# A change to a kernel

A Trainium2 kernel in Tile. Each change is traced through the code before it is run; then its result is given, and at the end why.

## The inputs

From the reference program:

~~~python
D_MODEL = 1024
BATCH = 1
SEQ = 512
DEPTH = 1
CHUNK = 64
EPS = 1e-6
HG_HEADS = 8
HG_DK = 128
HG_DV = D_MODEL // HG_HEADS
HG_WIDTH_K = HG_HEADS * HG_DK
HG_WIDTH_V = HG_HEADS * HG_DV
GDN_QK_HEADS = 8
GDN_V_HEADS = 16
GDN_DK = 128
GDN_DV = 128
GDN_WIDTH_K = GDN_QK_HEADS * GDN_DK
GDN_WIDTH_V = GDN_V_HEADS * GDN_DV
CONV_K = 4
D_FF = 2816
IN_SIZES = (HG_WIDTH_K, HG_WIDTH_K, HG_WIDTH_V, HG_WIDTH_V,
            GDN_WIDTH_K, GDN_WIDTH_K, GDN_WIDTH_V, GDN_V_HEADS, GDN_V_HEADS, GDN_WIDTH_V,
            D_MODEL, D_MODEL)
IN_WIDTH = sum(IN_SIZES)
kernel_name = "hgrn2_gdn_gated_macaron_block"
_drawn_inputs = setup_inputs
def setup_inputs(seed: int = 0) -> dict:
    key = jax.random.key(seed)
    ks = jax.random.split(key, 20)
    f32 = jnp.float32
    L = DEPTH
    def dense(k, shape):
        return jax.random.normal(k, shape, f32) * shape[-2] ** -0.5
    def gain(k, shape):
        return 1.0 + 0.05 * jax.random.normal(k, shape, f32)
    A = jax.random.uniform(ks[8], (L, GDN_V_HEADS), f32, 1.0, 16.0)
    dt = jnp.exp(jax.random.uniform(ks[9], (L, GDN_V_HEADS), f32, math.log(1e-3), math.log(1e-1)))
    dt_bias = dt + jnp.log(-jnp.expm1(-dt))
    return {
        "x": jax.random.normal(ks[0], (BATCH, SEQ, D_MODEL), f32),
        "ffn1_norm": gain(ks[1], (L, D_MODEL)),
        "ffn1_w_in": dense(ks[2], (L, D_MODEL, 2 * D_FF)),
        "ffn1_w_out": dense(ks[3], (L, D_FF, D_MODEL)),
        "mix_norm": gain(ks[4], (L, D_MODEL)),
        "w_in": dense(ks[5], (L, D_MODEL, IN_WIDTH)),
        "hgrn_lb_logits": 0.5 * jax.random.normal(ks[6], (L + 1, HG_WIDTH_K), f32),
        "hgrn_out_norm": gain(ks[7], (L, HG_DV)),
        "gdn_conv_w": 0.5 * jax.random.normal(ks[10], (L, CONV_K, 2 * GDN_WIDTH_K + GDN_WIDTH_V), f32),
        "gdn_a_log": jnp.log(A),
        "gdn_dt_bias": dt_bias,
        "gdn_out_norm": gain(ks[11], (L, GDN_DV)),
        "w_branch_hgrn": dense(ks[12], (L, HG_WIDTH_V, D_MODEL)),
        "w_branch_gdn": dense(ks[13], (L, GDN_WIDTH_V, D_MODEL)),
        "w_out": dense(ks[14], (L, D_MODEL, D_MODEL)),
        "ffn2_norm": gain(ks[15], (L, D_MODEL)),
        "ffn2_w_in": dense(ks[16], (L, D_MODEL, 2 * D_FF)),
        "ffn2_w_out": dense(ks[17], (L, D_FF, D_MODEL)),
        "final_norm": gain(ks[18], (D_MODEL,)),
    }
def setup_inputs(seed=0):
    import zlib
    import numpy as np
    out = dict(_drawn_inputs(seed))
    spreads = {}
    factors = {'hgrn_lb_logits': 3.155, 'hgrn_out_norm': 3.602, 'gdn_out_norm': 3.592, 'ffn2_norm': 3.122}
    for name, (base, spread) in spreads.items():
        noise = np.random.default_rng([zlib.crc32(name.encode()), seed]).standard_normal(out[name].shape)
        drawn = base * np.exp(spread * noise) if base else spread * noise
        out[name] = __import__('jax').numpy.asarray(drawn.astype(out[name].dtype))
    for name, factor in factors.items():
        out[name] = (out[name] * factor).astype(out[name].dtype)
    return out
~~~

## The kernel

This version passes the check below. Parts that the changes do not touch are left out, as marked.

~~~python
from contextlib import ExitStack, nullcontext
import numpy as np
import concourse.bass as bass
import concourse.tile as tile
from concourse import mybir
F32 = mybir.dt.float32
F32R = mybir.dt.float32r
I32 = mybir.dt.int32
AF = mybir.ActivationFunctionType
ALU = mybir.AluOpType
PSUM = bass.MemoryType.PSUM
DRAM = bass.MemoryType.DRAM
P = 128
T = 512
NT = T // P
D = 1024
KD = D // P
FF = 2816
KF = FF // P
EPS = 1e-6
HH = 8
QH = 8
VH = 16
C_F1, C_MX, C_F2, C_FN, C_HN, C_GN, C_LB, C_CV = 0, 8, 16, 24, 32, 33, 34, 50
# ... lines 25 to 33 stand in the diff
RW, SW, COMB, LEAD = 6, 4, 8, 9
FOLD1 = (0, 0, 0, 0, 1), (0, 0, 1)
FOLD2 = 0
ORDER = [*range(4, 19), 20, 21, 0, 1, 2, 3, 19]
# ... lines 38 to 45 stand in the diff
EASE = 2.5
LANES = {"a": 2, "b": 2, "d": 1, "e": 1}
WAIT = 4
# ... lines 49 to 52 left out
        self.left, self.at, self.idle, self.now = dict(places), {}, {}, 0.0
        self.busy, self.asked, self.cur, self.dense = [], [], None, False
    def start(self, rank, gen):
        th = type("Thread", (), {})()
        th.rank, th.gen, th.t = rank, gen, self.cur.t if self.cur else self.now
        self.resume(th)
    def fire(self, event):
        self.at[event] = self.cur.t
    def put(self, tag, n=1):
        self.left[tag] += n
    def resume(self, th):
        was, self.cur = self.cur, th
        th.want = next(th.gen, None)
# ... lines 66 to 112 left out
def body(tc, xT, cst, sqc, hmask, dta, w1o, w1a, w2a, wt, wn, wab, wbh, wbg, wo, w1b, w2b, yT, dbg=None):
    nc = tc.nc
    pe, act, dve, pool, sp = nc.tensor, nc.scalar, nc.vector, nc.gpsimd, nc.sync
    ctx = ExitStack()
    cp = ctx.enter_context(tc.tile_pool(name="cp", bufs=1))
    wp = ctx.enter_context(tc.tile_pool(name="wp", bufs=1))
    psd = ctx.enter_context(tc.tile_pool(name="psd", bufs=2, space=PSUM))
    psc = ctx.enter_context(tc.tile_pool(name="psc", bufs=1, space=PSUM))
    dr = ctx.enter_context(tc.tile_pool(name="dr", bufs=1, space=DRAM))
    cp.tile([P, 96], F32, name="edge")
    h = cp.tile([P, KD, T], F32, name="h")
    uh = cp.tile([P, KD, T], F32R, name="uh")
    ul = cp.tile([P, KD, T], F32R, name="ul")
    acc = cp.tile([P, T], F32, name="acc")
    rbc = cp.tile([P, T], F32, name="rbc")
    cs = cp.tile([P, 256], F32, name="cs")
    sq = cp.tile([P, 3, P], F32, name="sq")
    ident, tri, strict = sq[:, 0], sq[:, 1], sq[:, 2]
    hm = cp.tile([P, 5, 64], F32, name="hm")
    dtab = cp.tile([P, 32], F32, name="dtab")[:16, :2]
    ones = cp.tile([P, P], F32, name="ones")
    dve.memset(ones, 1.0)
    mhalf = cp.tile([P, 16], F32, name="mhalf")
    dve.memset(mhalf, -0.5)
    rcols = cp.tile([P, 16], F32, name="rcol")
    rcol, rhalf = rcols[:, 0:4], rcols[:, 8:12]
    taken = [0]
    def pair(lane=None):
# ... lines 141 to 146 left out
        raw = wp.tile([P, 512], F32, tag="raw", name="raw", bufs=RB)
# ... lines 148 to 153 left out
        pe.matmul(pt, ah, bh, start=first, stop=False)
        pe.matmul(pt, ah, bl, start=False, stop=False)
        pe.matmul(pt, al, bh, start=False, stop=last)
    def dense(src, nk, xs, m=P, n=T, lane=None):
        if lane is None:
            pt = psd.tile([P, T], F32, tag="mm", name="pmm")
# ... lines 160 to 187 left out
    def stats(pl, last):
        def sums():
            pt = psc.tile([P, T], F32, tag="pd", name="pst")
            for i in range(NT):
                c = slice(i * P, (i + 1) * P)
                pe.matmul(pt[:, i:i + 1], acc[:, c], ones[:, :1], start=True, stop=False)
                pe.matmul(pt[:, i:i + 1], last[:, c], ones[:, :1], start=False, stop=True)
            root(pl, pt[:, :4], rcol)
        def spread():
            pb = psc.tile([P, T], F32, tag="pd", name="pbc")
            for i in range(NT):
                pe.matmul(pb[:, i * P:(i + 1) * P], rcol[:, i:i + 1].to_broadcast([P, P]), ident,
                          start=True, stop=True)
            act.copy(rbc, pb)
        return sums, spread
# ... lines 203 to 208 left out
        def __init__(self, src, readers=1, fast=False):
            self.src, self.left, self.fast = src, readers, fast
    class Unit:
        def __init__(self, raws, operand, run, comb=None, drop=(), fold=None, lane=None):
            self.raws, self.operand, self.run, self.comb, self.drop, self.fold = raws, operand, run, comb, drop, fold
            self.lane = lane
    def plain(src, nk, xs, where, n=T, fold=False, roomy=lambda k: False):
        held = {}
        def unit(k):
            w_ = min(4, nk - k)
            raw = Raw(src[:, k * P:(k + w_) * P], fast=roomy(k))
            def run(hi, lo):
                if k == 0:
                    held["pt"] = where()
                for i in range(w_):
                    c = slice(i * P, (i + 1) * P)
                    mm3(held["pt"][:, :n], hi[:, c], lo[:, c], *xs(k + i), k + i == 0, k + i == nk - 1)
            return Unit([raw], lambda: raw.tile[:, :w_ * P], run, drop=(raw,), fold=raw.src if fold and k >= fold - 1 else None)
        return [unit(k) for k in range(0, nk, 4)], held
    def stream(units, fp, early, hooks, posts):
        waiting = [r for u in units for r in u.raws]
# ... lines 230 to 234 left out
        room = [99]
        def loads():
            while waiting and room[0]:
# ... lines 238 to 243 left out
                    wp.tile([P, T], F32, tag="raw", name="raw", bufs=RB)
                sp.dma_start(r.tile[:, :r.src.shape[-1]], r.src)
                n.append(waiting.pop(0))
                room[0] -= 1
        def ahead(t, most):
# ... lines 249 to 256 left out
            while combs[0] < min(t + COMB, len(units)) and not any(r in waiting for r in units[combs[0]].raws):
# ... lines 258 to 261 left out
            for l in (1, 0):
                for _ in range(most):
                    m = done[l]
                    i = lanes[l][m] if m < len(lanes[l]) else len(units)
                    if i >= min(t + LEAD, len(units)) or i >= combs[0] and units[i].fold is None or \
                            any(r in waiting for r in units[i].raws) or m >= WB // 2 and lanes[l][m - WB // 2] > t:
# ... lines 268 to 285 left out
        for t, u in enumerate(units):
            for f in hooks.get(t, ()):
                f()
            assert parts[t] and t not in fresh, t
            u.run(*parts[t][1:])
            for f in posts.get(t, ()):
# ... lines 292 to 299 stand in the diff
            def f():
                a, b = (z.tile if isinstance(z, Raw) else v[z] for z in (x, y))
                v[n] = fp.tile([P, T], F32, name="sw", bufs=SW)
                dve.tensor_tensor(v[n], a, b, op=op)
                for z in (x, y):
                    if isinstance(z, Raw):
                        z.left -= 1
            return f
        def prod(o, c, new=None):
            def run(hi, lo):
                if new:
                    v["pt"] = psc.tile([P, T], F32, tag="p" + new, name="px", bufs=LANES[new]) if new != "m" else \
                        psd.tile([P, T], F32, tag="mm", name="px")
                for i in range(4):
                    k = slice(i * P, (i + 1) * P)
                    mm3(v["pt"][:, one[c]], hi[:, k], lo[:, k], xo[o][0][:, i], xo[o][1][:, i], i == 0, i == 3)
            return run
        def sums(n, add, twice=False):
            t, pt = fp.tile([P, T], F32, name=n, bufs=2 if n == "fa" else 1), v["pt"]
            t2, p2, add = (x.rearrange("p (a t) -> p a t", t=256) for x in (t, pt, add))
            dve.tensor_tensor(t2, p2, add.to_broadcast([P, 2, 256]) if twice else add, op=ALU.add)
            return t
        def f0():
            v["p1"] = fp.tile([P, 256], F32, name="p1", bufs=2)
# ... lines 324 to 342 stand in the diff
        of = lambda n: lambda: v[n]
        s1, s2 = comb("s1", a21, a22, ALU.add), comb("s2", "s1", a11, ALU.subtract)
        return [
            Unit([a11, a21], raw(a11), prod(0, 0, "m"), drop=(a11,), fold=a11.src, lane=1),
            Unit([a22, a12], of("s2"), prod(2, 0, "a"), lane=0, comb=lambda: (s1(), s2())),
            Unit([], raw(a12), prod(3, 1), drop=(a12,), fold=a12.src, lane=1),
# ... lines 349 to 363 stand in the diff
        scaled = lambda k: lambda: dve.scalar_tensor_tensor(xn[:, k], h[:, k], cs[:, c0 + k:c0 + k + 1], rbc,
# ... lines 365 to 372 stand in the diff
    def ffn(w1, w2, c0, after, slow, lead=None, last=None):
        with tc.tile_pool(name="ff", bufs=1) as fp, \
                tc.manual_schedule(engines={x.engine for x in (pe, act, dve, pool, sp)}):
            room = lambda n, m, dt=F32: fp.tile([P, m, T], dt, tag="room" + n, name="room" + n)
            rooms = dict(a=room("a", 8), b=room("b", 9))
            xs = fp.tile([P, 28, T], F32R, name="xs")
            units, posts, hooks = [], {}, {}
            on = lambda t, f: posts.setdefault(t, []).append(f)
            mm = lambda: psd.tile([P, T], F32, tag="mm", name="pmm")
            lane = lambda x: lambda: psc.tile([P, T], F32, tag="p" + x, name="pmm", bufs=LANES[x])
            def gate(p, a, b, mul=dve):
                g = rooms["b"][:, p] if p < 9 else rooms["a"][:, p - 9] if p < 17 else \
                    fp.tile([P, T], F32, name="g", bufs=1)
                for x, y, c in zip(a, b, (slice(0, T),) if len(a) == 1 else (slice(0, 256), slice(256, 512))):
                    mul.tensor_tensor(g[:, c], x, y, op=ALU.mult)
                if p >= 17:
                    hi, lo = uh[:, 24 - p], ul[:, 24 - p]
                    act.copy(hi, g)
                    dve.tensor_tensor(lo, g, hi.bitcast(F32), op=ALU.subtract)
            def columns(pts, n, p, eng=dve, mul=dve):
                v = [None, None]
                def scale(i):
                    def f():
                        pt = pts[i]()
                        v[i] = fp.tile([P, T], F32, name=n[i], bufs=2 - i)
                        eng.tensor_tensor(v[i], pt, rbc, op=ALU.mult)
# ... lines 399 to 402 left out
            if lead is not None:
                pts, rest = opening(fp)
# ... lines 405 to 411 left out
            else:
                sums, spread = stats(fp, rbc)
                hooks[1], hooks[2] = [sums], [spread]
                start = 3
            for p in range(done, slow):
                us = []
                for n in range(2):
                    x, held = plain(w1[ORDER[p], n], KD, ux, lane("a" if lead is None else "b") if p == done and (lead is None or n == 0) else mm, fold=FOLD1[lead is None][p], roomy=lambda k: n if lead is not None or p else 0)
                    units += x
                    us.append((len(units) - 1, held))
                f = columns([lambda x=x: x["pt"] for _, x in us], ("fa", "uc"), p)
                on(max(us[0][0], start), f[0])
                on(us[1][0], f[1])
                on(us[1][0], f[2])
# ... lines 426 to 432 stand in the diff
            def part(p):
                def f():
                    if p == 9:
                        rb = room("b", 9, F32R)
                        freed.extend(rb[:, k] for k in range(9))
                    hi, lo = freed.pop(0), freed.pop(0)
                    g = rooms["b"][:, p] if p < 9 else rooms["a"][:, p - 9]
                    act.copy(hi, g)
                    dve.tensor_tensor(lo, g, hi.bitcast(F32), op=ALU.subtract)
                    go[ORDER[p]] = moved[ORDER[p]] = hi, lo
# ... lines 443 to 454 left out
            for d in range(KD if last is None else KD - 1):
                x, held = plain(w2[d], KF, lambda k, d=d: go[k] if d < 2 else moved[k], mm, fold=FOLD2 * (d == 0),
                                roomy=lambda k, d=d: d < 2 and k % 8 == 4)
                units += x
                def close(d=d, held=held):
                    dve.scalar_tensor_tensor(h[:, d], held["pt"], 0.5, h[:, d], op0=ALU.mult, op1=ALU.add)
                    after(d, fp)
                on(len(units) - 1, close)
                if d == 0 and last is None:
                    on(len(units) - 1, move)
# ... lines 465 to 470 stand in the diff
                sp.dma_start(spill[d], h[:, d])
            if c0 is not None:
                prep(d, c0)
            if defer and d == KD - 1:
                act.activation(rbc, h[:, d], AF.Square)
# ... lines 476 to 482 left out
                raws[kt] = wp.tile([P, 512], F32, tag="raw", name="raw", bufs=RB)
# ... lines 484 to 497 left out
        pts = [psd.tile([P, T], F32, tag="mm", name="pmm") for _ in range(2)]
        pts += [psc.tile([P, T], F32, tag="pa", name="pmm", bufs=LANES["a"]) for _ in range(2)]
# ... lines 500 to 524 left out
    def last(go, pl, units, on, hooks):
# ... lines 526 to 530 left out
        for q in range(2):
            c = slice(q * 256, q * 256 + 256)
            x, held = plain(w2b[KD - 1], KF, lambda k, c=c: [x[:, c] for x in go[k]],
                            lambda: psd.tile([P, T], F32, tag="mm", name="pmm"), 256)
# ... lines 535 to 537 left out
            def close(c=c, held=held, s=s):
                dve.scalar_tensor_tensor(h[:, KD - 1, c], held["pt"][:, :256], 0.5, h[:, KD - 1, c],
                                         op0=ALU.mult, op1=ALU.add)
                act.activation(s, h[:, KD - 1, c], AF.Square)
            def sums(q=q, s=s, r=r):
# ... lines 543 to 548 left out
            def scale(c=c, r=r):
                pb = psc.tile([P, T], F32, tag="pe", name="pbc", bufs=LANES["e"])
# ... lines 551 to 565 left out
            for i, f in enumerate((sums, scale)):
                if q:
                    on(len(units) - 1, f)
                else:
                    hooks.setdefault(len(units) + 2 + i, []).append(f)
    hd = dr.tile([KD, P, T], F32, name="hd")
# ... lines 572 to 577 stand in the diff
        sp.dma_start(dbg["h2"], h)
    ffn(w1b, w2b, C_F2, nextnorm(None), 3, last=last)
    ctx.close()
def mixer(tc, mp, e):
    nc = tc.nc
# ... lines 583 to 590 stand in the diff
    def v3(ap, a):
        return ap.rearrange("p (a b) -> p a b", a=a)
    def bc(ap, n):
        return ap.unsqueeze(2).to_broadcast([ap.shape[0], ap.shape[1], n])
# ... lines 595 to 597 left out
        def f(name, shape=(P, T), dt=F32):
            return mp.tile(list(shape), dt, tag=tag, name=name, bufs=bufs)
        return f
    op = [alloc(f"op{i}", 1) for i in range(8)]
    ta = alloc("ta", TA)
# ... lines 603 to 627 left out
    beta = nat[:, :, 32:48]
    gx = mp.tile([P, 5, NT, 16], F32, name="gx")
# ... lines 630 to 636 stand in the diff
    V = lambda n: ("use", "DVE", 0.21 + 0.001 * n)
    A = lambda n: ("use", "ACT", 0.2 + 0.0009 * n)
    T_ = lambda n: ("use", "PE", n)
    S = ("use", "SP", 0.4)
    taken = {}
    def place(tag, name, shape, n):
# ... lines 643 to 645 left out
        return places[tag](name, shape)
    def decays(pab):
        dt_b, a_log = dta[:, 0:1], dta[:, 1:2]
        ab = h[:64, 0]
        yield "use", "POOL", .6
# ... lines 651 to 664 stand in the diff
        yield V(512)
        dve.scalar_tensor_tensor(w[0], z2, -1.0, z2, op0=ALU.mult, op1=ALU.min)
        yield A(512)
# ... lines 668 to 719 left out
        yield S
        sp.dma_start(gtd, gt)
# ... lines 722 to 752 stand in the diff
        dve.tensor_scalar(f, fs, cf[:, 1, i:i + 1], cf[:, 0, i:i + 1], op0=ALU.mult, op1=ALU.add)
        tag = ("kn", "vb")[i % 2]
        yield "get", tag, 1
        yield V(512)
        ke = place(tag, "ke", (P, T), 4)
        dve.tensor_scalar(ke, fs, cf[:, 2, i:i + 1], cf[:, 1, i:i + 1], op0=ALU.mult, op1=ALU.add)
        hf[i] = f, ke
        D.put("ta")
# ... lines 761 to 767 stand in the diff
        yield "on", ("Q", i), ("F", i)
        qq, (f, ke) = hq[i], hf[i]
        tag_q, tag_k, ln_ = ("fs", "ut")[i % 2], ("kn", "vb")[i % 2], "ab"[i % 2]
# ... lines 771 to 774 left out
        q4 = qp.rearrange("p (c g b) -> p c g b", c=NT, b=2)
# ... lines 776 to 786 left out
        at = place("on", "ah", (P, NT, P), 8)
# ... lines 788 to 811 left out
        fl, held = f, "at"
# ... lines 813 to 907 left out
        ss, rho = tm("hss", (P, NT)), tm("hrho", (P, NT))
        on = place(tag_o, "hon", (P, NT, P), 4)
        for c in range(NT):
            yield A(300)
            act.activation(on[:, c], po[:, c * P:(c + 1) * P], AF.Square, accum_out=ss[:, c:c + 1])
        yield V(4)
        dve.tensor_scalar(rho, ss, 4.0 / P, 4.0 * EPS * 4.0 * P, op0=ALU.mult, op1=ALU.add)
        yield "lag", EASE
# ... lines 916 to 923 stand in the diff
                                     op0=ALU.mult, op1=ALU.mult)
        D.put("a")
# ... lines 926 to 929 left out
        pt = ps("pt")
# ... lines 931 to 936 left out
        act.activation(oh, pt, AF.Copy, scale=gn)
        yield V(560)
        dve.scalar_tensor_tensor(ol, pt, gn, oh.bitcast(F32), op0=ALU.mult, op1=ALU.subtract)
        D.put("d")
        D.put(tag_o)
        D.fire(("O", i))
    def h_pair(p_):
        yield "on", ("o", 2 * p_), ("o", 2 * p_ + 1)
        D.put("n2")
        D.put("gz")
# ... lines 947 to 956 stand in the diff
        y = ta("cy")
        act.activation(y, ci[:, :T], AF.Copy, scale=wc[0])
        for j in range(1, 4):
            yield V(550)
            dve.scalar_tensor_tensor(y, ci[:, j:j + T], wc[j], y, op0=ALU.mult, op1=ALU.add)
        yield A(512)
        th = ci[:, :T]
        act.activation(th, y, AF.Tanh, scale=0.5)
# ... lines 965 to 993 left out
        pt = ps("ptk", "e")
# ... lines 995 to 1010 left out
        sm = st["sm"] = places["sm"]("sm", (P, 8, 8))
# ... lines 1012 to 1093 left out
        vb = G["vb"][u % 3 * 2 + i]
        yield T_(Patient(.5))
        pt = ps("ptv", "e")
# ... lines 1097 to 1122 left out
        qs = e["acc"]
# ... lines 1124 to 1171 left out
    def g_rec(u, st):
        yield "on", ("I", u), ("W", u, 0), ("W", u, 1), ("N", u), *([("R", u - 2)] if u > 1 else []), \
            *(["more"] if u else [("x", 0), ("we", 0), ("w", 0)])
        kq, kn, at, ut, sm = (st[k] for k in ("kq", "kn", "at", "ut", "sm"))
        vb = G["vb"][u % 3 * 2:u % 3 * 2 + 2]
# ... lines 1177 to 1203 left out
        for c in range(NT):
            pk = None
            if c > 0:
# ... lines 1207 to 1215 left out
                xs = [x[:, :P], x[:, P:]]
            else:
                xs = [vb[0][:, c], vb[1][:, c]]
# ... lines 1219 to 1252 left out
                D.fire(("s", u, c))
        D.put("s")
        D.fire(("K", u))
# ... lines 1256 to 1263 stand in the diff
        pool.tensor_tensor(rho, rho, mhalf[:, :8], op=ALU.pow)
        yield "lag", EASE
        ons = []
# ... lines 1267 to 1273 left out
        for i in range(2):
# ... lines 1275 to 1296 left out
            D.start((6, u), keep(od[2 * u + i], og, "on", ("od", 2 * u + i)))
    def keep(to, tile_, tag, event=None):
        yield S
        sp.dma_start(to, tile_)
        yield "lag", LAG["out"]
# ... lines 1302 to 1333 stand in the diff
        g = ta("yh")
        act.copy(g, pt)
        D.put("mm")
        D.start((6, d), keep(md[d], g, "ta", ("y", d)))
    def gate(key, g, t, o):
# ... lines 1339 to 1345 stand in the diff
        D.put("mm")
        if t == 3:
            D.fire(key)
# ... lines 1349 to 1367 left out
    def two(*tags):
        return lambda: [places[t]("so" + t, dt=F32R) for t in tags]
    def one(tag):
        def make():
            ab = places[tag]("sop", (P, 2, T), F32R)
# ... lines 1373 to 1391 stand in the diff
        yield "on", ("wbg", d)
        yield *V(512), 1
        dve.scalar_tensor_tensor(g, g, 1.0, pts[d], op0=ALU.add, op1=ALU.mult)
        D.put("mm")
# ... lines 1396 to 1408 left out
    def closing():
        for d, q in wbgs:
# ... lines 1411 to 1414 left out
            for j in range(4):
# ... lines 1416 to 1418 left out
                if k == 0:
                    pts[d] = psd.tile([P, T], F32, tag="mm", name="pmm")
                c = slice(j * P, (j + 1) * P)
                mm3(pts[d], hi[:, c], lo[:, c], *so[k], k == 0, k == VH - 1)
            D.put("w")
            if q == 3:
# ... lines 1425 to 1431 stand in the diff
    hq, hf, hv_, hg_ = {}, {}, {}, {}
    pl = lambda n, shape: places[n]("g" + n, shape)
    ex = lambda i, *shape: op[i](f"x{i}", shape)
    tb, big, col = (P, NT, P), (P, 2, NT, P), (P, 256)
    def claim(name, tag, n, shape, zero=False):
# ... lines 1437 to 1448 left out
    def second():
# ... lines 1450 to 1454 left out
    def more():
# ... lines 1456 to 1466 left out
        pool.memset(G["ut2"], 0.0)
        D.fire(("ut", 2))
        e_ = ex(7, P, 4, 256)
        for i, n in enumerate(("x", "we", "w")):
            G[n].append(e_[:, i])
# ... lines 1472 to 1485 stand in the diff
        for x in todo:
# ... lines 1487 to 1493 stand in the diff
            if k == "F" and i > 5:
                need = need + [("o", i - 6)]
# ... lines 1496 to 1505 stand in the diff
                yield "use", "SP", 0.5
                x = choose()
            line.append(x)
            D.fire(("f", x))
            D.fire(("line", len(line)))
            for q, src in enumerate(weights(*x)):
# ... lines 1512 to 1514 left out
                raw = wp.tile([P, 512], F32, tag="raw", name="raw", bufs=RB)
# ... lines 1516 to 1518 left out
        for d, q in wbgs:
            yield "get", "raw", 1
            yield S
            raw = wp.tile([P, 512], F32, tag="raw", name="raw", bufs=RB)
# ... lines 1523 to 1528 left out
    def maker(key, raw):
# ... lines 1530 to 1553 left out
        act.copy(hi, raw)
        yield V(512)
        dve.tensor_tensor(lo, raw, hi.bitcast(F32), op=ALU.subtract)
        D.put("raw")
        made[key] = hi, lo
# ... lines 1559 to 1565 stand in the diff
                yield "get", "n2", 1
                hv_[i] = place("n2", "v", (P, NT, 256), 4)
                yield "get", "gz", 1
                hg_[i] = place("gz", "hg", (P, NT, 256), 4)
# ... lines 1570 to 1576 left out
                            pt = psd.tile([P, T], F32, tag="mm", name="pnat")
# ... lines 1578 to 1590 left out
                        pt = psd.tile([P, T], F32, tag="mm", name="pmm")
# ... lines 1592 to 1599 left out
            for q in range(2):
                yield "on", ("slab", (x, q))
                hi, lo = made[x, q]
                for j in range(4):
# ... lines 1604 to 1608 left out
                        pt = psd.tile([P, T], F32, tag="mm", name="pmm")
                    a, b = o_h[kt] if k == "y" else ux(kt)
                    c = slice(j * P, (j + 1) * P)
                    mm3(pt, hi[:, c], lo[:, c], a, b, kt == 0, kt == KD - 1)
                D.put("w")
            if k in "qkv":
                out = G["vb"][i // 2 % 3 * 2 + i % 2].rearrange("p c b -> p (c b)") if k == "v" else \
# ... lines 1616 to 1657 stand in the diff
        D.start((2, i), h_head(i))
    for i in range(4):
        D.start((2, i), h_pair(i))
    for name, tag, n, shape in (("kn", "kn", 3, tb), ("qm", "qm", 2, tb), ("n2", "n2", 2, big),
                                ("gz", "gz", 2, (P, NT, 256)), ("at", "at", 4, tb), ("vb", "vb", 4, tb),
                                ("m", "fs", 1, (P, 32, 32)), ("t0", "ft", 1, (P, 32, 8)), ("t12", "ln", 1, (P, 2, 32, 8)), ("x", "x", 1, col),
                                ("we", "we", 1, col), ("w", "w", 1, col)):
        D.start((6, 0), claim(name, tag, n, shape))
    D.start((6, 0), claim("ut", "ut", 1, (P, 8, P), True))
    D.start((6, 0), claim("t64", "t64", 2, (P, 4, 64), True))
# ... lines 1668 to 1673 stand in the diff
        D.start((4, u, 3), g_w(u, 1, st[u]))
        D.start((3, u), g_inv(u, st[u]))
        D.start((2, u), g_rec(u, st[u]))
    homes = [([("E", 7)], "gb", two("gb", "gb")), ([("R", 4)], None, two("at", "at")),
             ([("N", 7)], None, two("gm", "qm")), ([("R", 5)], None, two("at", "at")), ([("I", 6)], None, one("n2")),
# ... lines 1679 to 1681 left out
    for k, (wait, get, make) in enumerate(homes):
# ... lines 1683 to 1685 left out
    with tc.manual_schedule(engines={x.engine for x in (pe, act, dve, pool, sp)}):
# ... lines 1687 to 1693 left out
        pt = dense(wo[d], KD, lambda k: ms[k])
# ... lines 1695 to 1713 left out
        conv.reshape(4, 32, P).transpose(2, 1, 0).reshape(P, 128)], axis=1)
# ... lines 1715 to 1725 left out
    wt = np.concatenate([_cols(part[j]) for j in (0, 1, 4, 5, 6, 10, 11, 9)])
# ... lines 1727 to 1742 left out
        wbh=_cols(f["w_branch_hgrn"][0]), wbg=_cols(f["w_branch_gdn"][0]), wo=_cols(f["w_out"][0]),
        w1b=w1b, w2b=w2b)
    return {k: np.ascontiguousarray(v, dtype=np.float32) for k, v in out.items()}
def kernel(**inputs):
# ... lines 1747 to 1750 left out
    args = [nc.dram_tensor(n, a.shape, F32, kind="ExternalInput").ap() for n, a in arrays.items()]
    args.append(nc.dram_tensor("yT", (P, KD, T), F32, kind="ExternalOutput").ap())
# ... lines 1753 to 1757 left out
~~~

## The check

Each version is built for the chip and then run in the instruction-level simulator with its race detector on. The run must end, and the outputs must be finite and agree with the reference within bounds. A version can fail by a data race, a semaphore race, a deadlock, NaN or inf, wrong values, a read of memory that it has not written, or a refusal by the build. The simulator fills memory that was never written with NaN and refuses most reads of bytes that still belong to an earlier tile. Tile gives a tile its slot at its first write; tiles of one tag take their slots in the order in which the code first writes them, while other ready work may be reordered; a deadlock over slots is found when the kernel is built.

## Change 1, to the kernel above

~~~diff
--- before.py
+++ after.py
@@ -25,9 +25,9 @@
 C_N = C_CV + 32 * 4
 LEVELS = (1, 2, 4, 8, 16)
 DENSE = (
-    "F0 Q0 F1 Q1 B0 F2 Q2 F3 Q3 B1 D0 F4 Q4 F5 Q5 B2 F6 Q6 F7 Q7 B3 "
-    "k0 q0 k1 q1 y0 y1 y2 y3 v0 v1 y4 y5 y6 y7 k2 q2 v2 v3 z0 z1 k3 q3 v4 v5 z2 z3 k4 q4 v6 v7 z4 z5 "
-    "k5 q5 v8 v9 z6 z7 k6 q6 v10 v11 z8 z9 k7 q7 v12 v13 z10 z11 v14 v15 z12 z13 z14 z15 "
+    "Q0 F1 Q1 B0 F2 Q2 F3 Q3 B1 D0 F4 Q4 F5 Q5 B2 F6 Q6 F7 Q7 B3 "
+    "k0 q0 k1 q1 y0 y1 y2 y3 v0 v1 y4 y5 y6 y7 k2 q2 v2 v3 k3 q3 v4 v5 k4 q4 "
+    "v6 v7 k5 q5 v8 v9 k6 q6 v10 v11 k7 q7 v12 v13 v14 v15 "
 )
 MERGE = (None, None, "a", "a", "b", "b", None, None)
 WB = 6
@@ -38,8 +38,8 @@
 EXTRA = ((1, 3, 5, 7), (1, 3, 5, 7), (1, 3, 5, 7), (5, 7))
 TA = 6
 RB = 3
-KEEP = 2
-STAY = (15,)
+AHEAD = (*(("z", i) for i in range(16)), *(("t", i) for i in range(16)))
+SLOW = 3
 CONVS = 7
 SLACK = 0.8
 LAG = dict(raw=3.5, gb=6.5, nb=6, m=7, out=5, back=6)
@@ -292,8 +292,8 @@
                 f()
             ahead(t, 2)
         assert not waiting
-    def fast(w, p, xo, fp, at, posts, gate):
-        src = lambda n, q: w[ORDER[p], n][:, q * 512:(q + 1) * 512]
+    def fast(cols, xo, fp, at, posts, outs, fold):
+        src = lambda n, q: cols[n][:, q * 512:(q + 1) * 512]
         a11, a21, a22, a12 = (Raw(src(*x), r, True) for x, r in (((0, 0), 3), ((1, 0), 2), ((1, 1), 2), ((0, 1), 2)))
         v, one = {}, (slice(0, 256), slice(256, 512))
         def comb(n, x, y, op):
@@ -324,19 +324,13 @@
             act.copy(v["p1"], v["pt"][:, one[0]])
         def f2():
             v["ua"] = sums("fa", v["p1"], True)
-        def f3():
-            act.activation(v["ua"][:, one[1]], v["ua"][:, one[1]], AF.Silu)
         def f4():
             v["uu"] = sums("uu", v["ua"][:, one[0]], True)
             v["vb"] = fp.tile([P, 256], F32, name="vb", bufs=2)
             dve.tensor_tensor(v["vb"], v["pt"][:, one[1]], v["uu"][:, one[0]], op=ALU.add)
         def f6():
             v["uc"] = sums("uc", v["uu"])
-        def f7():
-            act.activation(v["uc"][:, one[1]], v["uc"][:, one[1]], AF.Silu)
-        def f8():
-            ua, uc = v["ua"], v["uc"]
-            gate(p, (ua[:, one[1]], uc[:, one[1]]), (uc[:, one[0]], v["vb"]))
+        f3, f7, f8 = (lambda f=f: f(v) for f in outs)
         for t, f in ((0, f0), (2, f2), (3, f3), (4, f4), (6, f6), (7, f7), (8, f8)):
             posts.setdefault(at + t, []).append(f)
         raw = lambda x: lambda: x.tile
@@ -349,15 +343,19 @@
             Unit([], of("s1"), prod(1, 1, "b"), lane=0),
             Unit([], of("s3"), prod(4, 0), lane=0, comb=comb("s3", a11, a21, ALU.subtract)),
             Unit([], of("s4"), prod(5, 1, "m"), lane=0, comb=comb("s4", a12, "s2", ALU.subtract)),
-            Unit([], raw(a22), prod(6, 0), drop=(a22,), fold=a22.src if p >= 15 or p < 7 else None, lane=1)]
-    def operands(c0, xs, rooms, start, hooks):
+            Unit([], raw(a22), prod(6, 0), drop=(a22,), fold=a22.src if fold else None, lane=1)]
+    def operands(c0, xs, rooms, start, hooks, late=None):
         xn = rooms["a"]
         t1, t2 = (rooms["b"][:, 5 + 2 * i:7 + 2 * i].rearrange("p a (b t) -> p (a b) t", t=256) for i in range(2))
         xo = [[xs[:, 4 * o + 2 * i:4 * o + 2 * i + 2].rearrange("p a (b t) -> p (a b) t", t=256) for i in range(2)]
-              for o in range(7)]
+              for o in ((0, 1, 2, 3, 4, 0, 5) if late else range(7))]
         b11, b12 = xn[:, :4, :256], xn[:, :4, 256:]
         b21, b22 = xn[:, 4:, :256], xn[:, 4:, 256:]
-        what = {0: b11, 1: t1, 2: t2, 3: b21, 4: b12, 5: b22, 6: t2}
+        t3 = rooms["b"][:, 3:5].rearrange("p a (b t) -> p (a b) t", t=256) if late else b12
+        what = {0: b11, 1: t1, 2: t2, 3: b21, 4: t3, 5: b22, 6: t2, 7: b12}
+        if late:
+            xo[5], rest = ([x[:, k, 256:] for x in (uh, ul)] for k in (slice(4, 8), slice(0, 4)))
+            xo.append(rest)
         high = lambda o: lambda: act.copy(xo[o][0], what[o])
         low = lambda o: lambda: dve.tensor_tensor(xo[o][1], what[o], xo[o][0].bitcast(F32), op=ALU.subtract)
         less = lambda eng, t, x, y: lambda: eng.tensor_tensor(t, x, y, op=ALU.subtract)
@@ -365,8 +363,12 @@
                                                             op0=ALU.mult, op1=ALU.mult)
         work = ((scaled(0), scaled(1)), (scaled(2), scaled(3), less(dve, t1, b12, b11)),
                 (high(0), scaled(4), scaled(5)), (scaled(6), scaled(7), low(0)),
-                (less(dve, b12, b22, b12), less(dve, t2, b22, t1), high(3), high(2)), (low(2), low(3), high(1)),
+                (less(dve, t3, b22, b12), less(dve, t2, b22, t1), high(3), high(2)), (low(2), low(3), high(1)),
                 (low(1), less(dve, t2, b21, t2), high(4)), (low(4), high(5)), (low(5), high(6)), (low(6),))
+        if late:
+            work = (*work[:7], (low(4), high(6)), (low(6),))
+            for t, fs in ((0, (high(5),)), (1, (low(5),)), (10, (high(7),)), (11, (low(7),))):
+                hooks.setdefault(late + t, []).extend(fs)
         for t, fs in enumerate(work):
             hooks.setdefault(start + t, []).extend(fs)
         return xo
@@ -426,7 +428,13 @@
                 hooks.setdefault(us[1][0] + 1, []).append(f[3])
             xo = operands(c0, xs, rooms, start, hooks)
             for p in range(slow, KF):
-                units += fast(w1, p, xo, fp, len(units), posts, gate)
+                first, second = slice(0, 256), slice(256, 512)
+                def silu(n):
+                    return lambda v: act.activation(v[n][:, second], v[n][:, second], AF.Silu)
+                def close(v, p=p):
+                    gate(p, (v["ua"][:, second], v["uc"][:, second]), (v["uc"][:, first], v["vb"]))
+                units += fast([w1[ORDER[p], n] for n in range(2)], xo, fp, len(units), posts,
+                              (silu("ua"), silu("uc"), close), p >= 15 or p < 7)
             end = len(units)
             go, moved = [None] * KF, [None] * KF
             freed = [xs[:, k] for o in (0, 2, 3, 1, 4, 5, 6) for k in range(4 * o, 4 * o + 4)]
@@ -465,6 +473,52 @@
             if last is not None:
                 last(go, fp, units, on, hooks)
             stream(units, fp, 3 if lead is None else 2, hooks, posts)
+    def projections(c0, ahead, weights, to, follow):
+        with tc.tile_pool(name="fp", bufs=1) as fp, \
+                tc.manual_schedule(engines={x.engine for x in (pe, act, dve, pool, sp)}):
+            rooms = {n: fp.tile([P, m, T], F32, tag="room" + n, name="room" + n) for n, m in (("a", 8), ("b", 9))}
+            xs = fp.tile([P, 24, T], F32R, name="xs")
+            units, posts, hooks = [], {}, {}
+            on = lambda t, f: posts.setdefault(t, []).append(f)
+            mm = lambda: psd.tile([P, T], F32, tag="mm", name="pmm")
+            lane = lambda: psc.tile([P, T], F32, tag="pa", name="pmm", bufs=LANES["a"])
+            shape = lambda x: dict(func=AF.Silu) if x[0] == "z" else dict(func=AF.Tanh, scale=0.5)
+            sums, spread = stats(fp, rbc)
+            hooks[1], hooks[2] = [sums], [spread]
+            for i in range(2 * SLOW):
+                x, held = plain(weights(ahead[i]), KD, ux, lane if i < 2 else mm, fold=i > 3, roomy=lambda k: i % 2)
+                units += x
+                def close(i=i, held=held):
+                    o = fp.tile([P, T], F32, name="o", bufs=4)
+                    dve.tensor_tensor(o, held["pt"], rbc, op=ALU.mult)
+                    act.activation(o, o, **shape(ahead[i]))
+                    sp.dma_start(to(ahead[i]), o)
+                on(max(len(units) - 1, 3), close)
+            end = len(units)
+            xo = operands(c0, xs, rooms, 3, hooks, late=end)
+            for i in range(2 * SLOW, len(ahead), 2):
+                first, second = slice(0, 256), slice(256, 512)
+                o = []
+                def one(v, i=i, o=o):
+                    o.extend(fp.tile([P, T], F32, name="o", bufs=4) for _ in range(2))
+                    act.activation(o[0][:, first], v["ua"][:, second], **shape(ahead[i]))
+                def two(v, i=i, o=o):
+                    act.activation(o[0][:, second], v["uc"][:, second], **shape(ahead[i]))
+                    sp.dma_start(to(ahead[i]), o[0])
+                def three(v, i=i, o=o):
+                    act.activation(o[1][:, first], v["uc"][:, first], **shape(ahead[i + 1]))
+                    act.activation(o[1][:, second], v["vb"], **shape(ahead[i + 1]))
+                    sp.dma_start(to(ahead[i + 1]), o[1])
+                units += fast([weights(x) for x in ahead[i:i + 2]], xo, fp, len(units), posts, (one, two, three), False)
+            def home(o, k, n):
+                return lambda: pool.dma_start((uh, ul)[n][:, k, :256], xo[o][n].bitcast(F32))
+            for j, (o, k) in enumerate(((0, slice(0, 4)), (3, slice(4, 8)))):
+                for n in range(2):
+                    on(end + 16 + 14 * j + 7 * n, home(o, k, n))
+            x, held = plain(weights(follow), KD, ux, lane, roomy=lambda k: True)
+            units += x
+            stream(units, fp, 3, hooks, posts)
+            return held["pt"]
     def nextnorm(c0, spill=None, defer=False, **sqt):
         def after(d, pl):
             if spill is not None:
@@ -572,6 +626,11 @@
     ffn(w1a, w2a, C_F1, nextnorm(C_MX, hd, defer=True), 5, lead=lead)
     if dbg is not None and "h1" in dbg:
         sp.dma_start(dbg["h1"], h)
+    zd = dr.tile([QH, P, 2, T], F32, name="zd")
+    td = dr.tile([2 * KD, P, T], F32, name="td")
+    place = {"Q": 0, "F": 8, "q": 16, "k": 24, "v": 32, "t": 48, "z": 64}
+    opened = projections(C_MX, AHEAD, lambda x: wt[place[x[0]] + x[1]],
+                         lambda x: zd[x[1] // 2, :, x[1] % 2] if x[0] == "z" else td[x[1]], ("F", 0))
     with tc.tile_pool(name="mp", bufs=1) as mp:
         mixer(tc, mp, locals())
     if dbg is not None and "h2" in dbg:
@@ -583,8 +642,8 @@
     pe, act, dve, pool, sp = nc.tensor, nc.scalar, nc.vector, nc.gpsimd, nc.sync
     cs, ident, tri, strict, hm, ones, mhalf = (e[k] for k in ("cs", "ident", "tri", "strict", "hm", "ones", "mhalf"))
     uh, ul, rbc, rcols, rcol, rhalf, h = (e[k] for k in ("uh", "ul", "rbc", "rcols", "rcol", "rhalf", "h"))
-    psc, dr, dense, slab, wp, mm3, ux, hd, dbg = (
-        e[k] for k in ("psc", "dr", "dense", "slab", "wp", "mm3", "ux", "hd", "dbg"))
+    psc, dr, dense, slab, wp, mm3, ux, hd, zd, td, dbg = (
+        e[k] for k in ("psc", "dr", "dense", "slab", "wp", "mm3", "ux", "hd", "zd", "td", "dbg"))
     wt, wn, wab, wbh, wbg, wo, dta, psd = (e[k] for k in ("wt", "wn", "wab", "wbh", "wbg", "wo", "dtab", "psd"))
     def ps(name, lane="d"):
         return psc.tile([P, T], F32, tag="p" + lane, name=name, bufs=LANES[lane])
@@ -630,7 +689,6 @@
     gam, gend, eg, eend, ek = (gx[:, i] for i in range(5))
     gtd = dr.tile([16, T], F32, name="gtd")
     md = dr.tile([KD, P, T], F32, name="md")
-    td = dr.tile([2 * KD, P, T], F32, name="td")
     od = dr.tile([VH, P, T], F32, name="od")
     D = Desk(wx0=1, wx1=1, wx2=1, wx3=1, mm=2, a=2, b=2, d=1, e=1, ta=TA, tm=6, thg=1, raw=RB, w=WB, n2=2, gz=2, fs=1, ut=1, t=3, kn=3, gm=1,
              qm=2, gb=2, ln=1, mi=3, mt=3, at=4, vb=4, t64=2, on=2, ft=1, x=1, we=1, w_=1, s=3)
@@ -651,14 +709,11 @@
         pool.memset(ab, 0.0)
         z = h[:64, 1]
         z2 = h[:16, 2]
-        yield "on", "rbc"
         yield A(512)
         act.copy(h[:64, 2], pab[64:128])
         yield *V(512), 1
         dve.tensor_tensor(z, pab[:64], h[:64, 2], op=ALU.add)
         D.put("mm")
-        yield *V(512), 1
-        dve.tensor_tensor(z, z, rbc[:64], op=ALU.mult)
         yield V(512)
         dve.tensor_scalar(z2, z[:16], dt_b, None, op0=ALU.add)
         w = [h[:16, 3 + i] for i in range(4)]
@@ -722,31 +777,24 @@
         yield "lag", LAG["out"]
         D.fire("decays")
     def h_q(i, pt):
-        yield "get", "ta", 2
-        yield "on", "rbc"
-        yield *V(512), 1
-        qs = ta("qs")
-        dve.tensor_tensor(qs, pt, rbc, op=ALU.mult)
-        D.put("mm")
-        yield A(512)
+        yield "get", "ta", 1
+        yield *A(512), 1
         th = ta("th")
-        act.activation(th, qs, AF.Tanh, scale=0.5)
+        act.activation(th, pt, AF.Tanh, scale=0.5)
         tag = ("fs", "ut")[i % 2]
         yield "get", tag, 1
         yield V(512)
         qq = hq[i] = place(tag, "qq", (P, NT, 192), 4)
-        dve.scalar_tensor_tensor(qq[:, :, :P], v3(th, NT), 1.0, v3(qs, NT), op0=ALU.add, op1=ALU.mult)
-        D.put("ta", 2)
+        dve.scalar_tensor_tensor(qq[:, :, :P], v3(th, NT), 1.0, v3(pt, NT), op0=ALU.add, op1=ALU.mult)
+        D.put("mm")
+        D.put("ta")
         D.fire(("Q", i))
     def h_f(i, pt):
         yield "get", "ta", 1
-        yield "on", "rbc"
-        yield *V(512), 1
+        yield *A(512), 1
         fs = ta("fs")
-        dve.tensor_tensor(fs, pt, rbc, op=ALU.mult)
-        D.put("mm")
-        yield A(512)
-        act.activation(fs, fs, AF.Tanh, scale=0.5)
+        act.activation(fs, pt, AF.Tanh, scale=0.5)
+        D.put("mm" if i else "a")
         yield "get", "at", 1
         yield V(512)
         f = place("at", "f", (P, T), 8)
@@ -761,7 +809,7 @@
         D.fire(("F", i))
     def h_v(i, t, o):
         yield A(300)
-        act.activation(hv_[i][:, t], o, AF.Copy, scale=rcol[:, t:t + 1])
+        act.copy(hv_[i][:, t], o)
         if t == 3:
             D.fire(("V", i))
     def h_head(i):
@@ -916,8 +964,6 @@
         yield "use", "POOL", 1.2
         pool.tensor_tensor(rho, rho, mhalf[:, :NT], op=ALU.pow)
         yield "lag", EASE
-        yield V(4)
-        dve.tensor_tensor(rho, rho, rcol, op=ALU.mult)
         for c in range(NT):
             yield V(150)
             dve.scalar_tensor_tensor(on[:, c], po[:, c * P:(c + 1) * P], rho[:, c:c + 1], g[:, c, hs],
@@ -947,10 +993,10 @@
         D.fire(("pair", p_))
     def conv(k, i, pt, out, n):
         yield "get", "ta", 2
-        yield *V(512), 1
+        yield *A(512), 1
         ci = ta("ci", (P, T + 32))[:, :T + 3]
         dve.memset(ci[:, :3], 0.0)
-        dve.tensor_tensor(ci[:, 3:], pt, rbc, op=ALU.mult)
+        act.copy(ci[:, 3:], pt)
         D.put("mm")
         wc = [cs[:, C_CV + 4 * i + j:C_CV + 4 * i + j + 1] for j in range(4)]
         yield A(512)
@@ -1256,8 +1302,8 @@
         yield "on", ("norm", u, 1), *[("o", u, c) for c in range(NT)]
         ss, rho, gz = sm[:, 5], sm[:, 6], G["gz"][u % 3].rearrange("p c b -> p (c b)")
         yield "use", "DVE", .4
-        dve.tensor_scalar(sm[:, 7, 0:4], sm[:, 0, 4:8], 4.0 * P * EPS, 16.0 * P * EPS * EPS, op0=ALU.mult, op1=ALU.add)
-        dve.scalar_tensor_tensor(v3(rho, 2), v3(ss, 2), 4.0 / P, sm[:, 7:8, 0:4].to_broadcast([P, 2, 4]),
+        dve.tensor_scalar(sm[:, 7, 0:4], sm[:, 0, 4:8], 1.0 * P * EPS, 4.0 * P * EPS * EPS, op0=ALU.mult, op1=ALU.add)
+        dve.scalar_tensor_tensor(v3(rho, 2), v3(ss, 2), 1.0 / P, sm[:, 7:8, 0:4].to_broadcast([P, 2, 4]),
                                  op0=ALU.mult, op1=ALU.add)
         yield "lag", EASE
         yield "use", "POOL", 1.4
@@ -1302,32 +1348,13 @@
         D.put(tag)
         if event:
             D.fire(event)
-    def tgate(i, pt):
-        yield "get", "ta", 1
-        yield *V(512), 1
-        g = ta("tg")
-        dve.tensor_tensor(g, pt, rbc, op=ALU.mult)
-        D.put("mm")
-        yield A(512)
-        act.activation(g, g, AF.Tanh, scale=0.5)
-        if i in stay:
-            stay[i] = g
-            D.fire(("t", i))
-        else:
-            D.start((6, i), keep(td[i], g, "ta", ("t", i)))
-    def zgate(i, pt):
-        yield "get", "ta", 1
-        yield *V(512), 1
-        o = ta("zg")
-        dve.tensor_tensor(o, pt, rbc, op=ALU.mult)
-        D.put("mm")
-        g = G["gz"][i // 2 % 3].rearrange("p c b -> p (c b)")[:, i % 2 * T:i % 2 * T + T]
-        yield A(512)
-        act.activation(g, o, AF.Tanh, scale=0.5)
-        yield V(512)
-        dve.scalar_tensor_tensor(g, g, 1.0, o, op0=ALU.add, op1=ALU.mult)
-        D.put("ta")
-        D.fire(("z", i))
+    def zgates(u):
+        yield "on", *([("Z", u - 3)] if u > 2 else [("gz", u) if u < 2 else "more"])
+        yield S
+        sp.dma_start(G["gz"][u % 3].rearrange("p c b -> p (c b)"), zd[u].rearrange("p a t -> p (a t)"))
+        yield "lag", LAG["back"]
+        D.fire(("z", 2 * u))
+        D.fire(("z", 2 * u + 1))
     def branch(d, pt):
         yield "get", "ta", 1
         yield *A(512), 1
@@ -1339,7 +1366,7 @@
         yield "get", "thg", 1
         yield A(300)
         th = places["thg"]("thg", (P, 256))
-        act.activation(th, o, AF.Tanh, scale=rhalf[:, t:t + 1])
+        act.activation(th, o, AF.Tanh, scale=0.5)
         yield V(256)
         dve.scalar_tensor_tensor(g[:, t], th, 1.0, o, op0=ALU.add, op1=ALU.mult)
         D.put("thg")
@@ -1373,19 +1400,17 @@
             return ab[:, 0], ab[:, 1]
         return make
     def merged(d):
-        yield "on", ("K", 7) if d < 2 else "projected", ("y", d), ("t", d), ("t", 8 + d), *([("ms", d - 3)] if d > 2 else [])
+        yield "on", ("K", 7), "projected", ("y", d), *([("ms", d - 3)] if d > 2 else [])
         yield "get", "mi", 1
         mi, tg = places["kn"]("mi"), places["vb"]("mt")
         yield S
         sp.dma_start(mi, md[d])
         yield S
         sp.dma_start(tg, td[d])
-        g = stay.get(8 + d)
-        if g is None:
-            yield "get", "ta", 1
-            g = ta("mg")
-            yield S
-            sp.dma_start(g, td[8 + d])
+        yield "get", "ta", 1
+        g = ta("mg")
+        yield S
+        sp.dma_start(g, td[8 + d])
         yield "lag", LAG["back"]
         yield V(512)
         dve.scalar_tensor_tensor(mi, tg, 1.0, mi, op0=ALU.add, op1=ALU.mult)
@@ -1425,7 +1450,6 @@
                 D.fire(("wbg", d))
     o_h = [None] * HH
     so, ms, pts = [None] * VH, [None] * 8, {}
-    stay = dict.fromkeys(STAY)
     wbgs = [(d, q) for q in range(4) for d in (0, 1)] + [(d, q) for d in range(2, 8) for q in range(4)]
     G = {"kq": [hv[:, i].rearrange("p (c a b) -> p c a b", c=NT, a=2) for i in range(3)]}
     st = [{} for _ in range(8)]
@@ -1472,14 +1496,13 @@
         G["tp"].append(e_[:, 3].rearrange("p (a b) -> p a b", a=8))
         D.fire("more")
     todo = [(w[0], int(w[1:])) for w in DENSE.split()]
-    gates = [("t", i) for i in range(16)]
     line, made, convs = [], {}, [x for x in todo if x[0] in "qkv"]
     def weights(k, i):
         if k == "B":
             return [wn[2 * i + q // 4][:, q % 4 * 512:q % 4 * 512 + 512] for q in range(8)]
         if k == "D":
             return [wab]
-        src = wbh[i] if k == "y" else wt[{"Q": 0, "F": 8, "q": 16, "k": 24, "v": 32, "t": 48, "z": 64}[k] + i]
+        src = wbh[i] if k == "y" else wt[{"Q": 0, "F": 8, "q": 16, "k": 24, "v": 32}[k] + i]
         return [src[:, q * 512:(q + 1) * 512] for q in range(2)]
     def choose():
         under = sum(("f", x) in D.at and x not in D.at for x in convs)
@@ -1487,7 +1510,7 @@
             k, i = x
             need = {"Q": [("pd", i - 2)] if i > 1 else [], "F": [("L", i - 4)] if i > 3 else [],
                     "B": [("pair", i - 2)] if i > 1 else [], "D": [],
-                    "y": [("O", 5), ("S", 6), ("S", 7)], "z": [("Z", i // 2 - 3)] if i > 5 else [("gz", i // 2) if i < 4 else "more"],
+                    "y": [("O", 5), ("S", 6), ("S", 7)],
                     "v": [("K", i // 2 - 3)] if i > 5 else [("vb", i) if i < 4 else "more"],
                     "q": [("I", i - 4)] if i > 3 else ["decays" if i < 3 else "more"],
                     "k": [("I", i - 4)] if i > 3 else ["decays" if i < 3 else "more"]}[k]
@@ -1496,10 +1519,9 @@
             if all(n in D.at for n in need) and not (k in "qkv" and under >= CONVS):
                 todo.remove(x)
                 return x
-        return gates.pop(0) if len(gates) > (KEEP if todo else 0) else None
     def loader():
         n = 0
-        while todo or gates:
+        while todo:
             yield "get", "raw", 1
             x = choose()
             while x is None:
@@ -1559,7 +1581,7 @@
         yield "lag", .4
         D.fire(("slab", key))
     def product():
-        for n in range(len(todo) + len(gates) + len(line)):
+        for n in range(len(todo) + len(line)):
             yield "on", ("line", n + 1)
             x = k, i = line[n]
             if k == "B":
@@ -1616,42 +1638,15 @@
                     G["kq"][i % 4][:, :, "kq".index(k)]
                 th = conv(x, {"q": 0, "k": 8, "v": 16}[k] + i, pt, out, 0 if k == "v" else NT)
             else:
-                th = h_q(i, pt) if k == "Q" else h_f(i, pt) if k == "F" else \
-                    tgate(i, pt) if k == "t" else zgate(i, pt) if k == "z" else branch(i, pt)
+                th = h_q(i, pt) if k == "Q" else h_f(i, pt) if k == "F" else branch(i, pt)
             D.start((3, 8, n) if k in "qk" else (5, n), th)
             if x == ("y", 7):
                 D.fire("branch")
         D.fire("projected")
         yield from closing()
-    def norm():
-        acc = e["acc"]
-        yield "get", "d", 1
-        yield "lag", 7.6
-        yield T_(1.8)
-        pt = ps("pst")
-        for i in range(NT):
-            c = slice(i * P, (i + 1) * P)
-            pe.matmul(pt[:, i:i + 1], acc[:, c], ones[:, :1], start=True, stop=False)
-            pe.matmul(pt[:, i:i + 1], rbc[:, c], ones[:, :1], start=False, stop=True)
-        yield V(4)
-        v = rcols[:, 4:8]
-        dve.tensor_scalar(v, pt[:, :4], 1.0 / (KD * P), EPS, op0=ALU.mult, op1=ALU.add)
-        D.put("d")
-        yield "use", "POOL", 1.2
-        pool.tensor_tensor(rcol, v, mhalf[:, :4], op=ALU.pow)
-        yield V(4)
-        dve.tensor_scalar(rhalf, rcol, 0.5, None, op0=ALU.mult)
-        yield "get", "d", 1
-        yield T_(.9)
-        pb = ps("pbc")
-        for i in range(NT):
-            pe.matmul(pb[:, i * P:(i + 1) * P], rcol[:, i:i + 1].to_broadcast([P, P]), ident, start=True, stop=True)
-        yield A(512)
-        act.copy(rbc, pb)
-        D.put("d")
-        D.fire("rbc")
     G["tp"] = [places["tp"]("gtp", (P, 8, 32))]
-    D.start((0,), norm())
+    D.left["a"] -= 1
+    D.start((5, -1), h_f(0, e["opened"]))
     D.start((3, -1), loader())
     D.start((9,), product())
     for i in range(8):
@@ -1668,6 +1663,7 @@
     D.start((6, 0), second())
     D.start((6, 0), more())
     for u in range(8):
+        D.start((6, u, 0), zgates(u))
         D.start((5, u), g_e(u, st[u]))
         D.start((4, u), g_n(u, st[u]))
         D.start((4, u, 2), g_w(u, 0, st[u]))
~~~

### Trace

1. Hunks in order.
- `DENSE` loses `F0` and all `z`; `KEEP`, `STAY` give way to `AHEAD` (16 z, 16 t) and `SLOW = 3`.
- `fast` takes `cols`, `outs`, `fold`; `operands` gains `late` (new `xo` slots, `t3`, halves of `uh`/`ul`); `ffn` passes `silu`/`close`.
- New `projections`: pool `fp` (`rooma` 8, `roomb` 9, `xs` 24 rows, `o` 4 bufs), PSUM tags `mm`, `pa`, `pb`, `pd`, stores to DRAM, `home` DMAs on `pool`.
- DRAM `zd`, `td`, and `opened`.
- Mixer: `rbc`/`rcol`/`rhalf` scalings removed, `tgate`, `zgate`, `norm` removed, `zgates` added, GDN norm constants divided by 4, `merged` waits changed, `D.left["a"] -= 1`.

2. The `ffn` refactor. `f3, f7, f8 = (lambda f=f: f(v) for f in outs)` binds each function by default argument; `close(v, p=p)` binds `p`; `first`, `second` have the same value on every trip. Arguments to `gate` and the fold test equal the old ones.

3. Unit counts in `projections`. `plain` with `nk = 8` gives 2 units, so 6 slow items fill units 0..11 and `end = 12`. `range(6, 32, 2)` gives 13 pairs; the printed list has 7 units, so they start at 12, 19, 26 … 96, and the `follow` item takes units 103 and 104. Pairs start at even `i`, so none mixes z and t. Closes fall at `max(1,3) = 3`, 3, 5, 7, 9, 11, after `spread` at hook 2 has written `rbc`. The first two items sit in the two `pa` banks and are read at post 3, long before unit 13 wants `pa`.

4. Slots of `xo` with `late`. The tuple (0,1,2,3,4,0,5) puts operand 6 in rows 20..23 of `xs`, the last of 24. `xo[5]` becomes `uh/ul[:, 4:8, 256:]` and `rest` becomes `uh/ul[:, 0:4, 256:]`; each is [P,4,256], as `b22` and `b12` are. Work starts at 3: `t3 = b22 - b12` at hook 7 goes to `roomb` rows 3:5, clear of `t1` (5:7) and `t2` (7:9), so `b12` stays intact for `high(7)`. `low(2)` at hook 8 reads `t2` before `less(dve, t2, b21, t2)` at hook 9; `high(6)` at 10 and `low(6)` at 11 follow.

5. Do the late writes clobber `uh`/`ul` under the slow items? The last `ux` reader is unit 11; `high(5)` is at hook 12, `low(5)` at 13. The first reader `prod(5, 1, "m")` is the sixth unit, 17. `high(7)`/`low(7)` at 22, 23 write rows 0:4, which only the `follow` item and the mixer read. All later than the slow reads.

6. The `home` copies land at posts 28, 35, 42, 49: `xo[0]` (b11) to `uh`, `ul` rows 0:4, columns :256; `xo[3]` (b21) to rows 4:8. With step 5, all four quarters hold the normalised input before unit 103. Is the operand legal? The source is a float32 view, the destination float32r. The Trainium skill, "DMA: Bandwidth & Descriptors", states that a float32r destination always casts and that a cast must be issued from GpSimd; the line uses `pool.dma_start`, SBUF to SBUF, no PSUM. What a cast does to a `hi` value already rounded by `act.copy` the Trainium skill does not say; re-rounding a value already in that format should leave it.

7. Output mapping. With p1 = a11·b11: `ua` first half is p1 + s2·(b22 − t1); `ua` second half adds a12·b21, giving C11 (item `i`, tokens 0..255), stored by `one` in `o[0][:, first]`. `uu` second half is ua-first + s3·(b22 − b12); `vb` = uu-first + s1·t1 = C22; `uc` second = uu-first-lane sum + s4·b22 = C12, `uc` first = C21. This agrees with the old `gate` pairing (`ua` second, `uc` second) and (`uc` first, `vb`), so `two` and `three` place them rightly. Both `o` tiles are written in creation order, fully, before their DMA. PSUM reads by ScalarE and VectorE are unchanged in kind.

8. Scaling in the mixer. `ux` now yields normalised values, so dropping `rbc` in `h_q`, `h_f`, `conv`, `decays`, and `rcol` in `h_v` is consistent. The gate was (tanh(r·o/2)+1)·o with the missing r supplied by `rho * rcol`; now `scale=0.5` on normalised `o` needs neither. The z gate was 2·silu, now `AF.Silu`; `rho` was (4·X)^-0.5, now X^-0.5, and all three constants (4→1, 16→4, 4→1) are divided by 4, which cancels the factor 2. `t` keeps Tanh with 0.5. The `B` and `D` products are left out; they are taken to use `uh`/`ul`.

9. `zgates`. `zd[u]` is [P,2,T], flattened to 1024 columns; `G["gz"]` is (P, 4, 256), also 1024, with item 2u in the first 512 as `i % 2 * T` had it. The waits match the old `need`: u = 0,1 `("gz", u)`, u = 2 `"more"`, u = 3..7 `("Z", u-3)`. `zd` and `td` are pool tiles written before the mixer, so Tile orders the reads. Dropping the `("t", d)` waits is needed, since nothing fires them now.

10. `opened`. It holds one `pa` bank over the pool exit; `psc` outlives `fp`. `D.left["a"] -= 1` leaves 1. Does counting match slot rotation? `h_f(0)` starts at time zero, needs one `ta`, reads the bank and puts `"a"`. The first mixer users of `pa` come after `("Q", i), ("F", i)`; the read depends on nothing later, so no cycle forms. `("f", ("F", 0))` is no longer fired; whether a line waits on it is left out.

11. Removed waits. `"rbc"` waits go from `decays`, `h_q`, `h_f` together with `norm`. Any other waiter is in lines left out. `norm` read `acc` before `qs = e["acc"]`; `stats` now does so earlier. `h_q` holds `mm` until its `fs`/`ut` slot is free; `Q i` already needs `("pd", i-2)` before loading, which limits that hold, and `ta` use drops from 2 to 1. `D0` needed no `rbc` ordering beyond the removed multiply. `merged` waits for both `("K", 7)` and `"projected"`, which fires before `closing`, so `closing` needing `mm` freed by `merged(0)` still proceeds.

12. Space. Against `ffn`, `xs` shrinks by 4 rows (8 KiB) and `o` adds 4 × 2 KiB = 8 KiB, while `g` (2 KiB) is absent. The pool is no larger than the one that fits. PSUM tags keep their `bufs`. In `stream`, `assert parts[t] and t not in fresh` depends on lines left out; the fold and `roomy` patterns resemble those of `ffn` with `early` 3.

13. Weighing. No printed line gives a certain fault. The riskiest new access is the rewrite of `uh`/`ul` in place; `late=end` puts it after unit 11, and the `home` posts end at 49, before the `follow` reads at 103. Remaining possibilities, in order: a build refusal (the `stream` assert, or the float32r DMA), a slot deadlock under the reshaped mixer schedule, small value errors. The forecast is a pass.

Verdict before the run: it passes the check (chance of passing: 66 in 100).

### Result

The version passed the check.

## Why change 1 passed

A near version deadlocked:

~~~text
DeadlockException: Deadlock detected!
Tile mt_13209 (needed by I-13235, InstDMACopy from kernel.py::1407) is waiting for a slot of tag 'vb' of pool 'mp' (bufs=4); all of that tag's slots are held by gvb_8647, gvb_8648, gvb_8726, gvb_9526.
If the tiles on a line above must be live at the same time, raise bufs= for their tag or give some of them another tag.
  line 1747, in kernel: with tile.TileContext(nc, schedule_with_timeline_sim=True) as tc:
~~~

From that version to this one (the hunks that bear on the fault; 5 others are left out):

~~~diff
--- before.py
+++ after.py
@@ -1399,5 +1401,5 @@
         return make
     def merged(d):
-        yield "on", ("K", 7) if d < 2 else "projected", ("y", d), *([("ms", d - 3)] if d > 2 else [])
+        yield "on", ("K", 7), "projected", ("y", d), *([("ms", d - 3)] if d > 2 else [])
         yield "get", "mi", 1
         mi, tg = places["kn"]("mi"), places["vb"]("mt")
~~~

The change held where `merged` claims `places["vb"]("mt")`, a tile of tag `vb` with 4 slots. The old wait, `("K", 7) if d < 2 else "projected"`, stood beside `("t", d)` and `("t", 8 + d)`. Before the change `"projected"` fired only after the `z` and `t` products as well, which likely kept `merged` late; not run.

The near version dropped the `t` waits and kept the either/or. For d = 2 the printed waits are then `"projected"` and `("y", 2)` alone, since `("ms", d - 3)` starts at d = 3. The `mt` load can thus be written while the four tiles of `claim("vb", "vb", 4, tb)` still have later users. The Desk does not stop it in the printed lines, because `merged` gets `"mi"`, not `"vb"`.

The message matches: `mt_13209`, needed by the DMA I-13235, waits for a slot of `vb` held by `gvb_8647`, `gvb_8648`, `gvb_8726` and `gvb_9526`. It names neither `d` nor the closing edge; likely work that frees `gvb` queues behind the stuck load under `tc.manual_schedule`.

The rule comes from the message and Tile's slot handling: a tile gets its slot at its first write and waits while all `bufs` slots are held. The passing line, `("K", 7), "projected"` for every `d`, puts `mt` after the chunk loop of `g_rec(7)`, which reads `G["vb"]`. The deadlock was found while building, so no program resulted.

The trace in hindsight. Step 11 touched the deciding line, noting that `merged` waits for both `("K", 7)` and `"projected"`, but checked only the `mm` banks and missed the `vb` slot that `("K", 7)` protects. Step 13 named another access as riskiest.

Step 7 is false where it puts "ua-first + s3·(b22 − b12)" in `uu`'s "second half": `prod(4, 0)` writes the first half, and the second half is ua-first + s1·t1 from `prod(1, 1, "b")`. `uc` second adds `uu` second, not the "uu-first-lane sum". The mapping to C11, C12, C21 and C22 that the step reaches is right.

Steps 8, 10, 11 and 12 rested on left-out lines. The pass settles the `stream` assert, the build of the float32r DMA and the values in the simulator; that cast on a chip is not run.

To carry over. When a change removes event waits from a scheduled thread that takes a tile of a shared tag, list who holds that tag's slots at that point. Then check, for every loop index, that the first write still comes after the last use of enough of those holders to free the slot it takes, or that those last uses neither queue behind it nor depend on it or on what queues behind it.
